# A change to a kernel

A Trainium2 kernel in Tile. Each change is traced through the code before it is run; then its result is given, and at the end why.

## The inputs

From the reference program:

~~~python
D_MODEL = 1024
BATCH = 1
SEQ = 512
DEPTH = 1
DEC_BATCH = 8
DEC_SEQ = 1
PAST_LEN = 4096
PAGE_SIZE = 128
D_POOL = D_MODEL // 2
POOL_WINDOWS = (2, 4, 8, 16)
POOL_GROUPS = len(POOL_WINDOWS)
POOL_GW = D_POOL // POOL_GROUPS
POOL_STATE = max(POOL_WINDOWS) - 1
D_RNN = D_MODEL
RNN_HEADS = 8
RNN_HD = D_RNN // RNN_HEADS
CONV_WIDTH = 4
LRU_C = 8.0
D_CHUNK = D_MODEL // 2
CHUNK = 128
CHUNK_GROUPS = 4
CHUNK_GW = D_CHUNK // CHUNK_GROUPS
N_BRANCH = 3
D_FF = 3 * D_MODEL
FFN_CONV = 3
EPS = 1e-6
IN_COLS = D_POOL + 2 * D_RNN + 2 * D_CHUNK + N_BRANCH * D_MODEL
IN_SPLITS = (D_POOL, D_POOL + D_RNN, D_POOL + 2 * D_RNN, D_POOL + 2 * D_RNN + 2 * D_CHUNK)
kernel_name = 'hybrid_pool_rglru_chunkmlp_decode_step'
_first_inputs = setup_inputs
_narrow_inputs = setup_inputs
~~~

The reference program's inputs, by name, type and shape:

~~~text
x_prompt: float32 [1, 512, 1024]
x_sample: float32 [8, 1, 1024]
state_pool: float32 [1, 8, 15, 512]
state_rnn_conv: float32 [1, 8, 3, 1024]
state_rnn_h: float32 [1, 8, 1024]
state_ffn_conv: float32 [1, 8, 2, 3072]
norm1_g: float32 [1, 1024]
w_in: float32 [1, 1024, 6656]
pool_w: float32 [1, 4, 128, 128]
pool_scale: float32 [1, 512]
rnn_conv_w: float32 [1, 4, 1024]
rnn_conv_b: float32 [1, 1024]
lru_wa: float32 [1, 8, 128, 128]
lru_ba: float32 [1, 1024]
lru_wx: float32 [1, 8, 128, 128]
lru_bx: float32 [1, 1024]
lru_lambda: float32 [1, 1024]
chunk_vnorm_g: float32 [1, 512]
chunk_ws: float32 [1, 4, 128, 128]
chunk_bs: float32 [1, 4, 128]
w_pa: float32 [1, 512, 1024]
w_pb: float32 [1, 1024, 1024]
w_pc: float32 [1, 512, 1024]
w_o: float32 [1, 1024, 1024]
norm2_g: float32 [1, 1024]
ffn_wg: float32 [1, 1024, 3072]
ffn_wu: float32 [1, 1024, 3072]
ffn_conv_w: float32 [1, 3, 3072]
ffn_conv_b: float32 [1, 3072]
ffn_wd: float32 [1, 3072, 1024]
final_norm_g: float32 [1024]
~~~

## The kernel

This version passes the check below.

~~~python
from contextlib import ExitStack
import numpy as np
import concourse.bass as bass
import concourse.tile as tile
from concourse import mybir
from concourse._compat import with_exitstack
F32 = mybir.dt.float32
F32R = mybir.dt.float32r
BF16 = mybir.dt.bfloat16
AF = mybir.ActivationFunctionType
ALU = mybir.AluOpType
PSUM = bass.MemoryType.PSUM
P = 128
D = 1024
SEQ = 512
NS = 8
T = SEQ + NS
TH = T // 2
KD = D // P
DP = 512
DC = 512
FF = 3 * D
MF = FF // P
HALF = MF // 2
KW = 6
EPS = 1e-6
WINDOWS = (2, 4, 8, 16)
T_A, T_BX, T_BG, T_U, T_V, T_GA, T_GB, T_GC = 0, 4, 12, 20, 24, 28, 36, 44
_PARAMS = [
    ("g1", 8), ("rcw", 32), ("rcb", 8), ("ba", 8), ("bx", 8), ("lam", 8), ("psc", 4), ("gv", 4),
    ("g2", 8), ("fcw", 72), ("fcb", 24), ("gf", 8), ("ws0", 4), ("bs0", 4),
]
PCOL, _o = {}, 0
for _n, _c in _PARAMS:
    PCOL[_n] = (_o, _c)
    _o += _c
NPAR = _o
S_H, S_RC, S_FF, S_PL = 0, 64, 64 + 192, 64 + 192 + 384
NSTATE = S_PL + 480
@with_exitstack
def trunk_kernel(ctx: ExitStack, tc: tile.TileContext, t: dict, o: dict):
    nc = tc.nc
    v, s, g, te = nc.vector, nc.scalar, nc.gpsimd, nc.tensor
    const = ctx.enter_context(tc.tile_pool(name="const", bufs=1))
    wp = ctx.enter_context(tc.tile_pool(name="wp", bufs=2))
    ap_ = ctx.enter_context(tc.tile_pool(name="act", bufs=1))
    pp = ctx.enter_context(tc.tile_pool(name="pp", bufs=4, space=PSUM))
    ctx.enter_context(tc.manual_schedule())
    def A(name, dt=F32, w=T):
        return ap_.tile([P, 536], dt, name=name, tag="a", bufs=NA)[:, :w]
    def PS(name):
        return pp.tile([P, 2, 512], F32, name=name, tag="ps")
    def acc(ps):
        return ps[:, :, :TH]
    def two(x):
        return x.rearrange("p (h c) -> p h c", h=2)
    def f(x):
        return x.bitcast(F32)
    xT = [A(f"x{k}") for k in range(KD)]
    par = const.tile([P, NPAR], F32, name="par")
    nc.scalar.dma_start(par, t["par"])
    sts = const.tile([P, NSTATE], F32, name="sts")
    wsT = const.tile([P, 4, P], F32, name="wsT")
    bsb = const.tile([P, 4, P], F32, name="bsb")
    def pc(n, i=0, m=1):
        c = PCOL[n][0] + i
        return par[:, c:c + m]
    class Chunk:
        def __init__(self, src, nk, nt=1, tag="", size=1024):
            self.src, self.nk, self.nt, self.tag, self.size = src, nk, nt, tag, size
            self.n = nk * nt * P
        def load(self, parts=(0, None)):
            if not hasattr(self, "raw"):
                self.raw = wp.tile([P, self.size], F32, name="raw" + self.tag, bufs=2 if self.tag else RAW)
            q = slice(parts[0] * P, parts[1] * P if parts[1] else self.n)
            nc.sync.dma_start(self.raw[:, q], self.src[:, q])
        def high(self, parts=(0, None)):
            if not hasattr(self, "h"):
                self.h = wp.tile([P, self.size], F32R, name="wh" + self.tag, bufs=2 if self.tag else HS)
            q = slice(parts[0] * P, parts[1] * P if parts[1] else self.n)
            s.activation(self.h[:, q], self.raw[:, q], AF.Copy)
        def low(self, parts=(0, None)):
            if not hasattr(self, "l"):
                self.l = wp.tile([P, self.size], F32R, name="wl" + self.tag, bufs=2 if self.tag else LS)
            q = slice(parts[0] * P, parts[1] * P if parts[1] else self.n)
            v.tensor_sub(self.l[:, q], self.raw[:, q], f(self.h[:, q]))
        def w(self, k, a=0):
            c = (k * self.nt + a) * P
            return self.h[:, c:c + P], self.l[:, c:c + P]
    def mm(ps, w, x, first, last, halves=(0, 1)):
        ops = ((w[0], x[0]), (w[0], x[1]), (w[1], x[0]))
        for n, (ww, xx) in enumerate(ops):
            for h in halves:
                te.matmul(ps[:, h, :TH], ww, xx[:, h * TH:(h + 1) * TH],
                          start=first and n == 0, stop=last and n == 2)
    now = [0.0]
    later = []
    def after(n, fn):
        later.append((now[0] + n, len(later) + done[0], fn))
    done = [0]
    def run_later(until):
        while later and min(later)[0] <= until:
            e = min(later)
            later.remove(e)
            done[0] += 1
            e[2]()
    def chain(n, fns):
        for i, fn in enumerate(fns):
            if fn:
                after(n + i, fn)
    jobs, order = [], []
    def job(parts, post, pre=None, halves=(0, 1), mid=None):
        jobs.append((parts, post, pre, halves, mid))
        for c, _, _ in parts:
            if c not in order:
                order.append(c)
    def run_jobs():
        ahead = [(LOADS, "raw", Chunk.load), (HLEAD, "h", Chunk.high), (LLEAD, "l", Chunk.low)]
        at = [0] * 3
        for n0 in [0, *range(2, len(jobs))]:
            group = jobs[n0:n0 + (2 if n0 == 0 else 1)]
            for _, _, pre, _, _ in group:
                if pre:
                    pre()
            i = max(order.index(c) for parts, *_ in group for c, _, _ in parts)
            for n, (lead, what, fn) in enumerate(ahead):
                while at[n] <= min(i + lead, len(order) - 1):
                    if not hasattr(order[at[n]], what):
                        fn(order[at[n]])
                    at[n] += 1
            pss = [PS("pj") for _ in group]
            ops = [[(c, a, X, k) for c, a, X in parts for k in range(c.nk)] for parts, *_ in group]
            for n, each in enumerate(zip(*ops)):
                for (c, a, X, k), ps, (_, _, _, halves, mid) in zip(each, pss, group):
                    if mid and mid[0] == n:
                        mid[1]()
                    mm(ps, c.w(k, a), X(k), n == 0, n == len(ops[0]) - 1, halves)
            for ps, each, (_, post, _, halves, _) in zip(pss, ops, group):
                now[0] += len(each) / 8 * len(halves) / 2
                post(ps)
                run_later(now[0] + 1e-6)
        run_later(1e9)
    def win(i):
        return Chunk(t["w_in"][i], KD)
    c_lru = [Chunk(t["lru"][i], 4, 1, "q", 512) for i in range(4)]
    c_pw = Chunk(t["pool_w"], 4, 1, "q", 512)
    ones = const.tile([P, 1], F32, name="ones")
    g.memset(ones, 1.0)
    ident = const.tile([P, P], F32, name="ident")
    g.memset(ident, 1.0)
    g.affine_select(out=ident, in_=ident, compare_op=ALU.is_equal, fill=0.0, base=0,
                    pattern=[[-1, P]], channel_multiplier=1)
    onesr = const.tile([P, P], F32R, name="onesr")
    v.tensor_copy(onesr, ones.to_broadcast([P, P]))
    small = const.tile([P, 4 * 23 + 8 * 11 + 8 * 9 + 24 * 10 + 4 * 8], F32, name="small")
    so, views = 0, {}
    for n, a, b in (("pool", 4, 23), ("rc", 8, 11), ("h", 8, 9), ("ff", 24, 10), ("cv", 4, 8)):
        views[n] = small[:, so:so + a * b].rearrange("p (a b) -> p a b", b=b)
        so += a * b
    rc = const.tile([P, 16], F32, name="rc")
    hb = const.tile([P, 16], F32, name="hb")
    sp2 = const.tile([P, 8], F32, name="sp2")
    sc = [const.tile([P, 8], F32, name=f"sc{i}") for i in range(4)]
    rst = const.tile([P, 8, NS], F32, name="rst")
    fst = const.tile([P, MF, NS], F32, name="fst")
    cx = const.tile([P, MF, NS], F32, name="cx")
    rcs = sts[:, S_RC:S_FF].rearrange("p (j r b) -> p j r b", j=8, r=3)
    ffs = sts[:, S_FF:S_PL].rearrange("p (m r b) -> p m r b", m=MF, r=2)
    pls = sts[:, S_PL:].rearrange("p (g b r) -> p g b r", g=4, b=NS)
    h0s = sts[:, S_H:S_RC].rearrange("p (j b) -> p j b", b=NS)
    def state_conv(r, n, taps, st, w, b):
        bc = lambda q: q.unsqueeze(2).to_broadcast([P, n, NS])
        for i in range(taps):
            d = r if i == 0 else cx[:, :n]
            g.tensor_tensor(d, st[:, :, i, :], bc(pc(w, i * n, n)), op=ALU.mult)
            g.tensor_tensor(r, r, d if i else bc(pc(b, 0, n)), op=ALU.add)
    def constants():
        nc.sync.dma_start(sts, t["sts"])
        nc.sync.dma_start(wsT, t["wsT"])
        nc.sync.dma_start(bsb.rearrange("p g i -> p (g i)"), t["bs"].partition_broadcast(P))
        g.iota(rc, pattern=[[1, 16]], base=1, channel_multiplier=0, allow_small_or_imprecise_dtypes=True)
        g.affine_select(out=wsT, in_=wsT, compare_op=ALU.is_ge, fill=0.0, base=0,
                        pattern=[[0, 4], [1, P]], channel_multiplier=-1)
        state_conv(rst, 8, 3, rcs, "rcw", "rcb")
        state_conv(fst, MF, 2, ffs, "fcw", "fcb")
        nc.gpsimd.dma_start(o["pool_old"], t["state_pool"][:, 1:, :])
        nc.gpsimd.dma_start(o["rconv_old"], t["state_rnn_conv"][:, 1:, :])
        nc.gpsimd.dma_start(o["ffn_old"], t["state_ffn_conv"][:, 1:, :])
    def softplus():
        lam = pc("lam", 0, 8)
        v.reciprocal(rc, rc)
        v.tensor_scalar_mul(hb, par[:, PCOL["ba"][0]:PCOL["ba"][0] + 16], 0.5)
        v.tensor_scalar_mul(sc[0], lam, -1.0)
        v.tensor_tensor(sc[1], sc[0], lam, op=ALU.max)
        s.activation(sc[2], sc[1], AF.Exp, scale=-1.0)
        v.tensor_scalar_add(sc[1], sc[2], 2.0)
        v.reciprocal(sc[3], sc[1])
        v.tensor_mul(sc[1], sc[2], sc[3])
        v.tensor_mul(sc[2], sc[1], sc[1])
        v.tensor_scalar(sc[3], sc[2], 1.0 / 17, 1.0 / 15, op0=ALU.mult, op1=ALU.add)
        for n in (13, 11, 9, 7, 5, 3, 1):
            v.tensor_mul(sc[3], sc[3], sc[2])
            v.tensor_scalar_add(sc[3], sc[3], 1.0 / n)
        v.tensor_mul(sc[3], sc[3], sc[1])
        v.tensor_scalar(sc[0], sc[0], 0.0, 2.0, op0=ALU.max, op1=ALU.mult)
        v.scalar_tensor_tensor(sp2, sc[3], 4.0, sc[0], op0=ALU.mult, op1=ALU.add)
    def hilo(x, name):
        h, l = A(name + "h", F32R), A(name + "l", F32R)
        s.activation(h, x, AF.Copy)
        v.tensor_sub(l, x, f(h))
        return h, l
    def hilos(xs, names):
        r = [(A(n + "h", F32R), A(n + "l", F32R)) for n in names]
        for x, (h, _) in zip(xs, r):
            s.activation(h, x, AF.Copy)
        for x, (h, l) in zip(xs, r):
            v.tensor_sub(l, x, f(h))
        return r
    def hilo_scaled(x, sc_, name):
        h, l = A(name + "h", F32R), A(name + "l", F32R)
        s.activation(h, x, AF.Copy, scale=sc_)
        v.scalar_tensor_tensor(l, x, sc_, f(h), op0=ALU.mult, op1=ALU.subtract)
        return h, l
    def square_add(a, x, name):
        q = A(name)
        s.activation(q, x, AF.Square)
        if a is None:
            return q
        v.tensor_add(a, a, q)
        return a
    def rstd_small(sums, d, name, c0=0, n=5, m=T // 5):
        ps = PS(name + "p")[:m, 0, :n]
        for i, sm in enumerate(sums):
            for q in range(n):
                te.matmul(ps[:, q:q + 1], sm[:, c0 + q * m:c0 + q * m + m], ones,
                          start=i + q == 0, stop=i == len(sums) - 1 and q == n - 1)
        w = [const.tile([P, 8], F32, name=f"{name}{i}")[:m, :n] for i in range(3)]
        rh, rl = [const.tile([P, 8], F32R, name=f"{name}{i}")[:m, :n] for i in "hl"]
        dg = [A(f"{name}d{i}", F32R)[:m, :n * m] for i in range(2)]
        def diag(i, x):
            v.tensor_tensor(dg[i].rearrange("p (n m) -> p n m", n=n), ident[:m, :m].unsqueeze(1).to_broadcast([m, n, m]),
                            f(x).unsqueeze(2).to_broadcast([m, n, m]), op=ALU.mult)
        v.tensor_scalar(w[0], ps, 1.0 / d, EPS, op0=ALU.mult, op1=ALU.add)
        s.activation(w[1], w[0], AF.Sqrt)
        with nc.allow_low_precision(reason="the second part makes up for it"):
            v.reciprocal(rh, w[1])
        v.tensor_mul(w[2], f(rh), f(rh))
        v.tensor_mul(w[2], w[2], w[0])
        diag(0, rh)
        v.tensor_scalar(w[2], w[2], -0.5, 0.5, op0=ALU.mult, op1=ALU.add)
        v.tensor_mul(rl, w[2], f(rh))
        diag(1, rl)
        return dg, m, n * m
    def rstd_psum(r, name):
        r, m, tot = r
        ps = PS(name + "b")
        for i, dg in enumerate(r):
            for h in range(tot // TH):
                te.matmul(ps[:, h, :TH], onesr[:m, :], dg[:, h * TH:(h + 1) * TH], start=i == 0, stop=i == 1)
        return ps
    def rstd_bcast(r, name):
        out = A(name + "r")
        s.activation(two(out), acc(rstd_psum(r, name)), AF.Copy)
        return out
    xg, xn, rs1 = [], [], []
    first = [win(T_BX + j) for j in range(8)]
    order += first[:2]
    sq1 = [None]
    def norm1_sums():
        for k in range(KD):
            sq1[0] = square_add(sq1[0], xT[k], f"xq{k}")
    def norm1_apply(ks):
        ys = [A(f"xs{k}") for k in ks]
        for y, k in zip(ys, ks):
            v.scalar_tensor_tensor(y, xT[k], pc("g1", k), rs1[0], op0=ALU.mult, op1=ALU.mult)
        xn.extend(hilos(ys, [f"xn{k}_" for k in ks]))
    hs = [None] * 8
    def lru(j, ext):
        d = {}
        def conv():
            y = A(f"bc{j}")
            d["bc"] = y
            s.activation(y[:, :SEQ], ext[:, 0:SEQ], AF.Identity, scale=pc("rcw", j), bias=pc("rcb", j))
            for r in range(1, 4):
                v.scalar_tensor_tensor(y[:, :SEQ], ext[:, r:r + SEQ], pc("rcw", 8 * r + j), y[:, :SEQ],
                                       op0=ALU.mult, op1=ALU.add)
            v.scalar_tensor_tensor(y[:, SEQ:], ext[:, 3 + SEQ:], pc("rcw", 24 + j), rst[:, j, :],
                                   op0=ALU.mult, op1=ALU.add)
            if j % 2 == 0:
                c_lru[j // 2].load()
        def split():
            d["x"] = hilo(d["bc"], f"bc{j}_")
            if j % 2 == 0:
                c_lru[j // 2].high()
                c_lru[j // 2].low()
        def gates():
            for n, off in (("r", 0), ("i", 8)):
                ps = PS("lru")
                mm(ps, c_lru[j // 2].w(2 * (j % 2) + off // 8), d["x"], True, True)
                y = A(f"{n}{j}")
                s.activation(two(y), acc(ps), AF.Tanh, scale=0.5, bias=hb[:, off + j:off + j + 1])
                d[n] = y
            th = d["r"]
            s.activation(th, th, AF.Tanh, scale=sp2[:, j:j + 1], bias=sp2[:, j:j + 1])
        def decay():
            th, u = d["r"], d["i"]
            v.scalar_tensor_tensor(u, u, 1.0, d["bc"], op0=ALU.add, op1=ALU.mult)
            q = A(f"q{j}")
            d["q"] = q
            g.tensor_scalar(th, th, 0.0, None, op0=ALU.max)
            g.tensor_scalar(q, th, 1.0, None, op0=ALU.add)
        def recip0():
            v.reciprocal(d["q"][:, :TH], d["q"][:, :TH])
        def recip1():
            v.reciprocal(d["q"][:, TH:], d["q"][:, TH:])
        def coef():
            q, u, th = d["q"], d["i"], d["r"]
            v.tensor_mul(u, u, q)
            v.tensor_mul(q, q, th)
            g.tensor_scalar(q, q, -2.0, 1.0, op0=ALU.mult, op1=ALU.add)
            roots.append((th, scan))
            if j % 2:
                for x, _ in roots:
                    s.activation(x, x, AF.Sqrt)
                chain(1, [fn for _, fn in roots])
                roots.clear()
        def scan():
            a, b, sq = d["q"], d["i"], d["r"]
            v.tensor_mul(b, b, sq)
            h = A(f"h{j}")
            hs[j] = h
            v.tensor_tensor_scan(h[:, :SEQ], a[:, :SEQ], b[:, :SEQ], 0.0, op0=ALU.mult, op1=ALU.add)
            v.tensor_mul(h[:, SEQ:], a[:, SEQ:], h0s[:, j, :])
            v.tensor_add(h[:, SEQ:], h[:, SEQ:], b[:, SEQ:])
            v.tensor_copy(views["h"][:, j, :], h[:, SEQ - 1:])
        return conv, split, None, gates, decay, recip0, recip1, coef
    roots = []
    held = {}
    def bx_raw(j, ps):
        ext = A(f"bx{j}", w=3 + T)
        g.memset(ext[:, :3], 0.0)
        s.activation(two(ext[:, 3:]), acc(ps), AF.Copy)
        held[j] = ext
    def bx_post(j, ps=None):
        if ps is None:
            ext = held.pop(j)
            v.tensor_mul(ext[:, 3:], ext[:, 3:], rs1[0])
        else:
            ext = A(f"bx{j}", w=3 + T)
            g.memset(ext[:, :3], 0.0)
            v.tensor_mul(two(ext[:, 3:]), acc(ps), two(rs1[0]))
        v.tensor_copy(views["rc"][:, j, :], ext[:, SEQ:])
        chain(max(0, int(LRU0 + LRUS * j) - now[0]), lru(j, ext))
    def bx_job(j):
        def post(ps):
            if j < 5:
                bx_raw(j, ps)
            else:
                bx_post(j, ps)
            if j == 0:
                norm1_sums()
            elif j == 3:
                rs1.append(rstd_small([sq1[0]], D, "n1"))
            elif j >= 4:
                if j == 4:
                    rs1[0] = rstd_bcast(rs1[0], "n1")
                if j < 7:
                    norm1_apply(range(3 * j - 12, min(3 * j - 9, 8)))
                after(RAWLAG, lambda: bx_post(j - 4))
                if j == 7:
                    after(RAWLAG + 0.5, lambda: bx_post(4))
        job([(first[j], 0, lambda k: xg[k])], post)
    for j in range(8):
        bx_job(j)
    ya = [None] * 4
    pd = [None] * 4
    merged = [None] * 8
    def pool_post(gi, ps):
        w = WINDOWS[gi]
        n = 15 + SEQ
        a = A(f"a{gi}", w=15 + T)
        g.memset(a[:, :15], 0.0)
        s.activation(two(a[:, 15:]), acc(ps), AF.Copy)
        x = A(f"pd{gi}")
        st = x[:, SEQ:]
        d = {}
        def sums():
            g.tensor_copy(views["pool"][:, gi, :], a[:, SEQ:])
            v.tensor_reduce(st, pls[:, gi, :, 16 - w:], axis=mybir.AxisListType.X, op=ALU.add)
            cur, k = a, 1
            while k < w:
                y = A(f"ps{gi}_{k}", w=n)
                lo = 2 * k - 1
                g.tensor_add(y[:, lo:n], cur[:, lo:n], cur[:, lo - k:n - k])
                cur, k = y, 2 * k
            d["cur"] = cur
        def means():
            cur = d["cur"]
            v.tensor_add(st, st, a[:, 15 + SEQ:])
            v.scalar_tensor_tensor(st, st, 1.0 / w, a[:, 15 + SEQ:], op0=ALU.mult, op1=ALU.subtract)
            v.scalar_tensor_tensor(x[:, :SEQ], cur[:, 15:n], 1.0 / w, a[:, 15:n], op0=ALU.mult, op1=ALU.subtract)
            v.tensor_mul(x[:, :w - 1], cur[:, 15:14 + w], rc[:, :w - 1])
            v.tensor_sub(x[:, :w - 1], x[:, :w - 1], a[:, 15:14 + w])
        def split():
            pd[gi] = hilo(x, f"pd{gi}_")
        def out():
            ps = PS("po")
            mm(ps, c_pw.w(gi), pd[gi], True, True)
            h, l = A(f"ya{gi}h", F32R), A(f"ya{gi}l", F32R)
            s.activation(two(h), acc(ps), AF.Copy, scale=pc("psc", gi))
            v.scalar_tensor_tensor(two(l), acc(ps), pc("psc", gi), two(f(h)), op0=ALU.mult, op1=ALU.subtract)
            ya[gi] = (h, l)
        chain(1, [sums, means, split, None, out])
    def pool_w():
        c_pw.load()
        c_pw.high()
        c_pw.low()
    ga = {}
    def a_job(gi):
        job([(win(T_A + gi), 0, lambda k: xn[k])], lambda ps, gi=gi: pool_post(gi, ps), pool_w if gi == 0 else None)
    def gate_jobs(i0, js, gt):
        for j in js:
            def post(ps, j=j):
                y = A("gt")
                s.activation(two(y), acc(ps), AF.Tanh, scale=0.5)
                gt[j] = y
            job([(win(i0 + j), 0, lambda k: xn[k])], post)
    def merge_jobs(c, i, X, gt, first):
        for a in range(2):
            def post(ps, j=2 * i + a):
                y = gt.pop(j)
                v.scalar_tensor_tensor(two(y), two(y), 1.0, acc(ps), op0=ALU.add, op1=ALU.mult)
                if first:
                    merged[j] = y
                else:
                    v.tensor_add(merged[j], merged[j], y)
            job([(c, a, lambda k: X[k])], post)
    def branch(i0, src, X, gt, n, lead, first):
        cs = [Chunk(src[i], 4, 2) for i in range(4)]
        gate_jobs(i0, range(n, n + lead), gt)
        for i in range(4):
            gate_jobs(i0, range(n + lead + 2 * i, min(8, n + lead + 2 * i + 2)), gt)
            merge_jobs(cs[i], i, X, gt, first)
    for gi in range(4):
        a_job(gi)
        gate_jobs(T_GA, range(sum(GA[:gi]), sum(GA[:gi + 1])), ga)
    branch(T_GA, t["w_pa"], ya, ga, sum(GA), GLEAD, True)
    vt = [None] * 4
    vst = [None]
    vtok = [None] * 4
    yc = [None] * 4
    mix = {}
    us = {}
    def v_post(k, ps):
        vt[k] = A(f"v{k}")
        s.activation(two(vt[k]), acc(ps), AF.Gelu_apprx_tanh)
        vst[0] = square_add(vst[0], vt[k], f"vq{k}")
    def vnorm_a():
        vst[0] = rstd_small([vst[0]], DC, "nv")
    def vnorm_b():
        r = rstd_bcast(vst[0], "nv")
        for k in range(4):
            v.scalar_tensor_tensor(vt[k], vt[k], pc("gv", k), r, op0=ALU.mult, op1=ALU.mult)
            v.tensor_copy(views["cv"][:, k, :], vt[k][:, SEQ:])
    def vtrans(c):
        ps = PS("vt")
        for k in range(4):
            te.transpose(ps[:, 0, k * P:(k + 1) * P], vt[k][:, c * P:(c + 1) * P], ident)
        vtok[c] = A(f"vtok{c}", w=512)
        s.activation(vtok[c], ps[:, 0, :], AF.Copy)
    def vmix(k):
        ps = PS("vm")
        for c in range(4):
            te.matmul(ps[:, 0, c * P:(c + 1) * P], vtok[c][:, k * P:(k + 1) * P], wsT[:, k, :], start=True, stop=True)
        m = A(f"mix{k}")
        v.tensor_tensor(m[:, :SEQ].rearrange("p (c i) -> p c i", c=4), ps[:, 0, :].rearrange("p (c i) -> p c i", c=4),
                        bsb[:, k:k + 1, :].to_broadcast([P, 4, P]), op=ALU.add)
        v.tensor_scalar(m[:, SEQ:], vt[k][:, SEQ:], pc("ws0", k), pc("bs0", k), op0=ALU.mult, op1=ALU.add)
        v.tensor_mul(us[k], us[k], m)
    def u_post(k, ps):
        us[k] = A(f"u{k}")
        s.activation(two(us[k]), acc(ps), AF.Gelu_apprx_tanh)
    def yc_split(k):
        yc[k] = hilo(us[k], f"yc{k}_")
    def v_last(ps):
        v_post(3, ps)
        chain(1, [
            vnorm_a, None, vnorm_b, None, lambda: (vtrans(0), vtrans(1)), lambda: (vtrans(2), vtrans(3)),
            lambda: (vmix(0), vmix(1)), lambda: (vmix(2), vmix(3), yc_split(0), yc_split(1)),
            lambda: (yc_split(2), yc_split(3)),
        ])
    for k in range(4):
        job([(win(T_V + k), 0, lambda k: xn[k])], v_last if k == 3 else lambda ps, k=k: v_post(k, ps))
    for k in range(4):
        job([(win(T_U + k), 0, lambda k: xn[k])], lambda ps, k=k: u_post(k, ps))
    branch(T_GC, t["w_pc"], yc, {}, 0, CLEAD, False)
    yb = [None] * 8
    mg = [None] * 8
    gb = {}
    def bg_post(j, ps):
        y = A(f"bg{j}")
        s.activation(two(y), acc(ps), AF.Gelu_apprx_tanh)
        v.tensor_mul(y, y, hs[j])
        yb[j] = hilo(y, f"yb{j}_")
    def pb_post(j, ps):
        y = gb[j]
        v.scalar_tensor_tensor(two(y), two(y), 1.0, acc(ps), op0=ALU.add, op1=ALU.mult)
        v.tensor_add(y, y, merged[j])
        mg[j] = hilo_scaled(y, 0.5, f"mg{j}_")
    for j in range(8):
        job([(win(T_BG + j), 0, lambda k: xn[k])], lambda ps, j=j: bg_post(j, ps))
    gate_jobs(T_GB, range(8), gb)
    for j in range(8):
        job([(Chunk(t["w_pb"][j], KD), 0, lambda k: yb[k])], lambda ps, j=j: pb_post(j, ps))
    xg2 = [None] * 8
    x1 = xT
    st2 = [None]
    def wo_post(j, ps):
        v.tensor_add(two(x1[j]), acc(ps), two(x1[j]))
        xg2[j] = hilo_scaled(x1[j], pc("g2", j), f"x1{j}_")
        st2[0] = square_add(st2[0], x1[j], f"x1q{j}")
    for j in range(8):
        job([(Chunk(t["w_o"][j], KD), 0, lambda k: mg[k])], lambda ps, j=j: wo_post(j, ps))
    rs2 = [None]
    st3 = [None, None]
    root = const.tile([P, 1], F32, name="root")
    fy = {}
    def fg_post(m, ps):
        ext = A(f"fg{m}", w=2 + T)
        g.memset(ext[:, :2], 0.0)
        if rs2[0] is None:
            s.activation(two(ext[:, 2:]), acc(ps), AF.Copy)
            return ext
        v.tensor_mul(two(ext[:, 2:]), acc(ps), two(rs2[0]))
        fg_rest(m, ext)
    def fg_rest(m, ext):
        v.tensor_copy(views["ff"][:, m, :], ext[:, SEQ:])
        y = A(f"fc{m}")
        s.activation(y[:, :SEQ], ext[:, :SEQ], AF.Identity, scale=pc("fcw", m), bias=pc("fcb", m))
        for r in range(1, 3):
            v.scalar_tensor_tensor(y[:, :SEQ], ext[:, r:r + SEQ], pc("fcw", r * MF + m), y[:, :SEQ],
                                   op0=ALU.mult, op1=ALU.add)
        v.scalar_tensor_tensor(y[:, SEQ:], ext[:, 2 + SEQ:], pc("fcw", 2 * MF + m), fst[:, m, :],
                               op0=ALU.mult, op1=ALU.add)
        s.activation(y, y, AF.Gelu_apprx_tanh)
        v.tensor_mul(y, y, rs2[0])
        fy[m] = y
    def g_post(m, ps):
        ext = fg_post(m, ps)
        if m == 0:
            held[0] = ext
            n2[0] = rstd_small([st2[0]], D, "n2")
        elif m == 1:
            rs2[0] = rstd_bcast(n2[0], "n2")
            for i, x in enumerate((held.pop(0), ext)):
                v.tensor_mul(x[:, 2:], x[:, 2:], rs2[0])
                fg_rest(i, x)
    n2 = [None]
    hh = [None] * MF
    def u2_post(m, ps):
        y = fy.pop(m)
        v.tensor_mul(two(y), acc(ps), two(y))
        hh[m] = hilo(y, f"h{m}_")
    def dn_post(p, j, ps, halves):
        if len(halves) == 2:
            v.tensor_add(two(x1[j]), acc(ps), two(x1[j]))
            if p == 1:
                if j == 0:
                    nc.scalar.dma_start(o["small"], small)
                    s.activation(root, ones, AF.Sqrt)
                st3[0] = square_add(st3[0], x1[j], f"x2q{j}")
            return
        h = halves[0]
        c = slice(h * TH, h * TH + TH)
        v.tensor_add(x1[j][:, c], ps[:, h, :TH], x1[j][:, c])
        q = A(f"x2q{j}{h}")
        v.tensor_mul(q[:, c], x1[j][:, c], x1[j][:, c])
        if j < 7:
            v.tensor_add(st3[0][:, c], st3[0][:, c], q[:, c])
        else:
            st3[1] = q
            if h == 1:
                last(1, sums(1))
    def sums(h):
        return rstd_small([st3[0], st3[1]], D, f"n3{h}", h * TH, 4, TH // 4)
    def last(h, r):
        ps = rstd_psum(r, f"n3{h}")
        c = slice(h * TH, h * TH + TH)
        for i, (j0, n) in enumerate(YG):
            y = A(f"y{h}{j0}", w=n * TH).rearrange("p (n c) -> p n c", n=n)
            for j in range(j0, j0 + n):
                v.scalar_tensor_tensor(y[:, j - j0, :], x1[j][:, c], pc("gf", j), ps[:, 0, :TH],
                                       op0=ALU.mult, op1=ALU.mult)
            (nc.sync if i % 2 == 0 else nc.scalar).dma_start(o["y"][:, j0:j0 + n, c], y)
    for p in range(2):
        for i in range(HALF // 2):
            for m in (p * HALF + 2 * i, p * HALF + 2 * i + 1):
                job([(Chunk(t["wg"][m], KD), 0, lambda k: xg2[k])], lambda ps, m=m: g_post(m, ps))
            for m in (p * HALF + 2 * i, p * HALF + 2 * i + 1):
                job([(Chunk(t["wu"][m], KD), 0, lambda k: xg2[k])], lambda ps, m=m: u2_post(m, ps))
        cs = [[(Chunk(t["wd"][p, j, q], KW), 0, lambda k, o=p * HALF + q * KW: hh[o + k]) for q in range(2)]
              for j in range(8)]
        n = 8 if p == 0 else 6
        for js, halves in ((range(n), (0, 1)), (range(n, 8), (0,)), (range(n, 8), (1,))):
            for j in js:
                mid = (TAIL, lambda: n2.append(sums(0))) if halves == (1,) and j == 6 else None
                mid = (0, lambda: last(0, n2.pop())) if halves == (1,) and j == 7 else mid
                job(cs[j], lambda ps, p=p, j=j, halves=halves: dn_post(p, j, ps, halves), None, halves, mid)
    warm = const.tile([P, 1], F32, name="warm")
    s.activation(warm, ones, AF.Gelu_apprx_tanh)
    wz = const.tile([P, 512], BF16, name="wz")
    v.memset(wz, 0.0)
    ps = PS("warm")
    for _ in range(WARM):
        te.matmul(ps[:, 0, :], wz[:, :P], wz, start=True, stop=True)
    c0, c1 = order[:2]
    for k in range(KD):
        nc.sync.dma_start(xT[k], t["x"][:, k, :])
        if k % 2 == 0:
            c0.load((k, k + 2))
            c1.load((k, k + 2))
    for k in range(KD):
        h, l = A(f"xg{k}_h", F32R), A(f"xg{k}_l", F32R)
        s.activation(h, xT[k], AF.Copy, scale=pc("g1", k))
        if k % 2 == 0:
            for c in (c0, c1):
                c.high((k, k + 2))
        v.scalar_tensor_tensor(l, xT[k], pc("g1", k), f(h), op0=ALU.mult, op1=ALU.subtract)
        if k % 2 == 0:
            for c in (c0, c1):
                c.low((k, k + 2))
        xg.append((h, l))
    after(1, constants)
    after(4, softplus)
    run_jobs()
NA, RAW, HS, LS, LOADS, HLEAD, LLEAD = 60, 4, 5, 4, 3, 3, 2
LRU0, LRUS, GLEAD, CLEAD = 8, 3.25, 6, 4
TAIL = 4
WARM = 9
YG = ((0, 1), (1, 2), (3, 2), (5, 2), (7, 1))
GA = (1, 1, 0, 0)
RAWLAG = 1
_SMALL = 4 * 23 + 8 * 11 + 8 * 9 + 24 * 10 + 4 * 8
_OUTS = {
    "y": (P, KD, T), "small": (P, _SMALL), "pool_old": (NS, 14, DP), "rconv_old": (NS, 2, D), "ffn_old": (NS, 1, FF),
}
def _layout(w):
    w = {k: np.asarray(a) for k, a in w.items()}
    con = np.ascontiguousarray
    def feat(a):
        return np.moveaxis(a.reshape(*a.shape[:-1], -1, P), -1, 0)
    def cols(a, nk, cw):
        n = a.shape[1] // cw
        return con(a.reshape(nk, P, n, cw).transpose(2, 1, 0, 3).reshape(n, P, nk * cw))
    x = np.concatenate([w["x_prompt"][0], w["x_sample"][:, 0]], 0)
    r = {"x": con(x.T.reshape(KD, P, T).transpose(1, 0, 2))}
    r["w_in"] = cols(w["w_in"][0], KD, P)
    r["w_pa"] = cols(w["w_pa"][0], 4, 2 * P)
    r["w_pb"] = cols(w["w_pb"][0], KD, P)
    r["w_pc"] = cols(w["w_pc"][0], 4, 2 * P)
    r["w_o"] = cols(w["w_o"][0], KD, P)
    r["wg"] = cols(w["ffn_wg"][0], KD, P)
    r["wu"] = cols(w["ffn_wu"][0], KD, P)
    wd = w["ffn_wd"][0].reshape(2, 2, KW, P, 8, P)
    r["wd"] = con(wd.transpose(0, 4, 1, 3, 2, 5).reshape(2, 8, 2, P, KW * P))
    lru = np.stack([w["lru_wa"][0], w["lru_wx"][0]])
    r["lru"] = con(lru.reshape(2, 4, 2, P, P).transpose(1, 3, 2, 0, 4).reshape(4, P, 512))
    r["pool_w"] = con(w["pool_w"][0].transpose(1, 0, 2).reshape(P, 512))
    r["wsT"] = con(w["chunk_ws"][0].transpose(2, 0, 1))
    r["bs"] = con(w["chunk_bs"][0].reshape(512))
    spread = lambda a: np.broadcast_to(a[None], (P, 4))
    r["par"] = con(np.concatenate([
        feat(w["norm1_g"][0]), feat(w["rnn_conv_w"][0]).reshape(P, 32), feat(w["rnn_conv_b"][0]),
        feat(w["lru_ba"][0]), feat(w["lru_bx"][0]), feat(w["lru_lambda"][0]), feat(w["pool_scale"][0]),
        feat(w["chunk_vnorm_g"][0]), feat(w["norm2_g"][0]), feat(w["ffn_conv_w"][0]).reshape(P, 72),
        feat(w["ffn_conv_b"][0]), feat(w["final_norm_g"]), spread(w["chunk_ws"][0][:, 0, 0]),
        spread(w["chunk_bs"][0][:, 0]),
    ], 1))
    sp, sr, sh, sf = (w[n][0] for n in ("state_pool", "state_rnn_conv", "state_rnn_h", "state_ffn_conv"))
    r["sts"] = con(np.concatenate([
        feat(sh).transpose(0, 2, 1).reshape(P, 64), feat(sr).transpose(0, 3, 2, 1).reshape(P, 192),
        feat(sf).transpose(0, 3, 2, 1).reshape(P, 384), feat(sp).transpose(0, 3, 1, 2).reshape(P, 480),
    ], 1))
    r["state_pool"], r["state_rnn_conv"], r["state_ffn_conv"] = con(sp), con(sr), con(sf)
    return r
def _results(r):
    y = r["y"].transpose(2, 1, 0).reshape(T, D)
    out, so = {}, 0
    for n, a, b in (("pool", 4, 23), ("rc", 8, 11), ("h", 8, 9), ("ff", 24, 10), ("cv", 4, 8)):
        q = r["small"][:, so:so + a * b].reshape(P, a, b)
        out[n] = q.transpose(2, 1, 0).reshape(b, a * P)
        so += a * b
    def state(n, rows, old):
        q = out[n]
        new = np.concatenate([r[old], q[rows:, None, :]], 1) if old else q[rows:]
        return q[None, None, :rows], new[None]
    pool = state("pool", 15, "pool_old")
    rconv = state("rc", 3, "rconv_old")
    ffn = state("ff", 2, "ffn_old")
    con = np.ascontiguousarray
    return tuple(con(a) for a in (
        y[None, :SEQ], y[SEQ:, None], *pool, *rconv, out["h"][None, :1], out["h"][None, 1:], *ffn,
        out["cv"][None, :, None, :],
    ))
def kernel(**inputs):
    import concourse.bacc as _bacc
    import concourse.tile as _tile
    from concourse.bass_utils import run_bass_kernel_spmd as _run
    nc = _bacc.Bacc("TRN2", target_bir_lowering=False, num_devices=1)
    arrays = {f"in_{n}": a for n, a in _layout(inputs).items()}
    t = {n[3:]: nc.dram_tensor(n, a.shape, F32, kind="ExternalInput").ap() for n, a in arrays.items()}
    o = {n: nc.dram_tensor(f"out_{n}", shape, F32, kind="ExternalOutput").ap() for n, shape in _OUTS.items()}
    with _tile.TileContext(nc) as tc:
        trunk_kernel(tc, t, o)
    r = _run(nc, [arrays], core_ids=[0])
    return _results({n: r.results[0][f"out_{n}"] for n in _OUTS})
~~~

## The check

Each version is built for the chip and then run in the instruction-level simulator with its race detector on. The run must end, and the outputs must be finite and agree with the reference within bounds. A version can fail by a data race, a semaphore race, a deadlock, NaN or inf, wrong values, a read of memory that it has not written, or a refusal by the build. The simulator fills memory that was never written with NaN and refuses most reads of bytes that still belong to an earlier tile. Tile gives a tile its slot at its first write; tiles of one tag take their slots in the order in which the code first writes them, while other ready work may be reordered; a deadlock over slots is found when the kernel is built.

## Change 1, to the kernel above

~~~diff
--- before.py
+++ after.py
@@ -158,8 +158,7 @@
         views[n] = small[:, so:so + a * b].rearrange("p (a b) -> p a b", b=b)
         so += a * b
     rc = const.tile([P, 16], F32, name="rc")
-    hb = const.tile([P, 16], F32, name="hb")
-    sp2 = const.tile([P, 8], F32, name="sp2")
+    sp4 = const.tile([P, 8], F32, name="sp4")
     sc = [const.tile([P, 8], F32, name=f"sc{i}") for i in range(4)]
     rst = const.tile([P, 8, NS], F32, name="rst")
     fst = const.tile([P, MF, NS], F32, name="fst")
@@ -189,7 +188,6 @@
     def softplus():
         lam = pc("lam", 0, 8)
         v.reciprocal(rc, rc)
-        v.tensor_scalar_mul(hb, par[:, PCOL["ba"][0]:PCOL["ba"][0] + 16], 0.5)
         v.tensor_scalar_mul(sc[0], lam, -1.0)
         v.tensor_tensor(sc[1], sc[0], lam, op=ALU.max)
         s.activation(sc[2], sc[1], AF.Exp, scale=-1.0)
@@ -202,8 +200,8 @@
             v.tensor_mul(sc[3], sc[3], sc[2])
             v.tensor_scalar_add(sc[3], sc[3], 1.0 / n)
         v.tensor_mul(sc[3], sc[3], sc[1])
-        v.tensor_scalar(sc[0], sc[0], 0.0, 2.0, op0=ALU.max, op1=ALU.mult)
-        v.scalar_tensor_tensor(sp2, sc[3], 4.0, sc[0], op0=ALU.mult, op1=ALU.add)
+        v.tensor_scalar(sc[0], sc[0], 0.0, 4.0, op0=ALU.max, op1=ALU.mult)
+        v.scalar_tensor_tensor(sp4, sc[3], 8.0, sc[0], op0=ALU.mult, op1=ALU.add)
     def hilo(x, name):
         h, l = A(name + "h", F32R), A(name + "l", F32R)
         s.activation(h, x, AF.Copy)
@@ -298,16 +296,15 @@
                 ps = PS("lru")
                 mm(ps, c_lru[j // 2].w(2 * (j % 2) + off // 8), d["x"], True, True)
                 y = A(f"{n}{j}")
-                s.activation(two(y), acc(ps), AF.Tanh, scale=0.5, bias=hb[:, off + j:off + j + 1])
+                s.activation(two(y), acc(ps), AF.Sigmoid, bias=pc("bx" if off else "ba", j))
                 d[n] = y
             th = d["r"]
-            s.activation(th, th, AF.Tanh, scale=sp2[:, j:j + 1], bias=sp2[:, j:j + 1])
+            s.activation(th, th, AF.Tanh, scale=sp4[:, j:j + 1])
         def decay():
             th, u = d["r"], d["i"]
-            v.scalar_tensor_tensor(u, u, 1.0, d["bc"], op0=ALU.add, op1=ALU.mult)
+            v.scalar_tensor_tensor(u, u, 2.0, d["bc"], op0=ALU.mult, op1=ALU.mult)
             q = A(f"q{j}")
             d["q"] = q
-            g.tensor_scalar(th, th, 0.0, None, op0=ALU.max)
             g.tensor_scalar(q, th, 1.0, None, op0=ALU.add)
         def recip0():
             v.reciprocal(d["q"][:, :TH], d["q"][:, :TH])
@@ -422,14 +419,14 @@
         for j in js:
             def post(ps, j=j):
                 y = A("gt")
-                s.activation(two(y), acc(ps), AF.Tanh, scale=0.5)
+                s.activation(two(y), acc(ps), AF.Sigmoid)
                 gt[j] = y
             job([(win(i0 + j), 0, lambda k: xn[k])], post)
     def merge_jobs(c, i, X, gt, first):
         for a in range(2):
             def post(ps, j=2 * i + a):
                 y = gt.pop(j)
-                v.scalar_tensor_tensor(two(y), two(y), 1.0, acc(ps), op0=ALU.add, op1=ALU.mult)
+                v.tensor_mul(two(y), acc(ps), two(y))
                 if first:
                     merged[j] = y
                 else:
@@ -485,7 +482,7 @@
     def v_last(ps):
         v_post(3, ps)
         chain(1, [
-            vnorm_a, None, vnorm_b, None, lambda: (vtrans(0), vtrans(1)), lambda: (vtrans(2), vtrans(3)),
+            vnorm_a, None, vnorm_b, None, None, lambda: (vtrans(0), vtrans(1)), lambda: (vtrans(2), vtrans(3)),
             lambda: (vmix(0), vmix(1)), lambda: (vmix(2), vmix(3), yc_split(0), yc_split(1)),
             lambda: (yc_split(2), yc_split(3)),
         ])
@@ -504,9 +501,9 @@
         yb[j] = hilo(y, f"yb{j}_")
     def pb_post(j, ps):
         y = gb[j]
-        v.scalar_tensor_tensor(two(y), two(y), 1.0, acc(ps), op0=ALU.add, op1=ALU.mult)
+        v.tensor_mul(two(y), acc(ps), two(y))
         v.tensor_add(y, y, merged[j])
-        mg[j] = hilo_scaled(y, 0.5, f"mg{j}_")
+        mg[j] = hilo(y, f"mg{j}_")
     for j in range(8):
         job([(win(T_BG + j), 0, lambda k: xn[k])], lambda ps, j=j: bg_post(j, ps))
     gate_jobs(T_GB, range(8), gb)
@@ -607,7 +604,7 @@
                 mid = (0, lambda: last(0, n2.pop())) if halves == (1,) and j == 7 else mid
                 job(cs[j], lambda ps, p=p, j=j, halves=halves: dn_post(p, j, ps, halves), None, halves, mid)
     warm = const.tile([P, 1], F32, name="warm")
-    s.activation(warm, ones, AF.Gelu_apprx_tanh)
+    s.activation(warm, ones, AF.Exp)
     wz = const.tile([P, 512], BF16, name="wz")
     v.memset(wz, 0.0)
     ps = PS("warm")
@@ -634,7 +631,7 @@
     after(4, softplus)
     run_jobs()
 NA, RAW, HS, LS, LOADS, HLEAD, LLEAD = 60, 4, 5, 4, 3, 3, 2
-LRU0, LRUS, GLEAD, CLEAD = 8, 3.25, 6, 4
+LRU0, LRUS, GLEAD, CLEAD = 8, 3.4, 6, 4
 TAIL = 4
 WARM = 9
 YG = ((0, 1), (1, 2), (3, 2), (5, 2), (7, 1))
~~~

### Trace

1. The hunks, in order.
 - Const pool: `hb` [P,16] and `sp2` [P,8] go, `sp4` [P,8] comes.
 - `softplus`: the `hb` write goes; the factors become 4.0 and 8.0, with output `sp4`.
 - `lru.gates`/`decay`: Sigmoid with bias from `par`, Tanh with scale `sp4`, `u*2*bc`, and the clamp at 0 on `th` is removed.
 - `gate_jobs`, `merge_jobs`, `pb_post`: Sigmoid, plain `tensor_mul`, and `hilo` in place of `hilo_scaled(..., 0.5)`.
 - `v_last`: one more `None`, so every function from `vtrans(0)` on runs one unit later. This touches PSUM tag "ps" and SBUF tag "a".
 - `warm` uses Exp.
 - `LRUS` goes from 3.25 to 3.4, which moves the `lru(j)` chains (tag "a").

2. Do the decay values survive? With S = softplus(-lam), `sc[3]` ends as atanh(e/(2+e)), half of log1p(e). Hence `8*sc[3] + 4*max(-lam,0)` = 4S. The old argument was 2S·(tanh(z/2)+1) = 4S·sigmoid(z), and the new one is 4S·sigmoid(z). The value `t` is the same, and a = (1-t)/(1+t) = exp(-8S·r). Closed.

3. Can the missing clamp put a negative number into Sqrt? Sigmoid is at least 0 and 4S is at least 0, so `th` is at least 0 up to table error, and the denominator stays near 1 or above. The old form subtracted nearly equal values when tanh was near -1; the new form does not. Nothing found.

4. Input gate and merges: `(u*2.0)*bc` equals the old `(tanh+1)*bc`. For the branches, the old sum carried 2·sigmoid per branch and 0.5 at the end. Now each of `merge_jobs` (both branches) and `pb_post` carries sigmoid alone, and `hilo` applies no factor. The factors agree in all three places.

5. Names and operands: `hb` was read only in `gates`, `sp2` likewise, and both readers changed. `pc("bx" if off else "ba", j)` is a [P,1] column of `par`, which the first `dma_start` writes. `sp4` is written by `softplus` at time 4, and the first `gates` runs at 8+3 = 11. A [128,1] pointer scale and bias are legal for ACTIVATE, by the Trainium skill's page "ScalarE: Activation LUTs". `tensor_mul(two(y), acc(ps), two(y))` has one PSUM input, within the one allowed to VectorE by the PSUM page. `warm` reads the memset `ones`.

6. Clock of `run_jobs`: `now` rises 1 per eight-chunk job and 0.5 per merge of four.
 - bx jobs end at 8. The a jobs with two gates end at 14, and six gates end at 20.
 - Eight merges end at 24, V ends at 28, U ends at 32.
 - Branch C gates 0..3 post at 33, 34, 35, 36, and gates 4, 5 at 37, 38. The first merge follows 38.

7. Is `yc` ready for that merge? `v_last` runs at 28, and function i runs at 29+i. The list is now `vnorm_a` 29, `vnorm_b` 31, vtrans(0,1) 34, vtrans(2,3) 35, vmix(0,1) 36, vmix(2,3) with split(0,1) 37, split(2,3) 38. The post at 38 calls `run_later(38+1e-6)`, so `yc[2]`, `yc[3]` exist before the merge. Just in time; no `None` is indexed.

8. The `lru` starts `int(8 + 3.4*j)`: 8, 11, 14, 18, 21, 25, 28, 31 (before: 8, 11, 14, 17, 21, 24, 27, 30). Within a chain: conv s, split s+1, gates s+3, decay s+4, coef s+7; the pair's scans come one after the odd coef. Scans: 19, 26, 33, 39. `bg_post(0)` reads `hs[0]` at 45 and `bg_post(7)` at 52, so all `hs` exist. This closes for order.

9. Do both delays still fit `bufs=NA` = 60 slots of tag "a"? A tile occupies a slot from its first write to its last reader. Standing tiles: `xT` 8 (read in `wo_post`) and `xn` 16 (read by BG and GB jobs), giving 24. `merged` adds 8 after 24, read in `pb_post`.
 - An `lru` chain holds 1 (ext or bc), then 3 (bc plus its two parts, later r, i, q), then 1 (h). An even j keeps 3 until its partner's scan.
 - Time 19: 24, gates 7, `ya` with the last `pd` parts 8, chains 14; the split, output and scan of that time keep it at 58 or less.
 - Time 31: 24 + 8 + `vt` 4 + `us` 3 + `dg` 2 + chains 14 = 55; the transient r, i of `gates` make 57.
 - Time 33: 24 + 8 + 4 + 4 + gt 1 + chains 16 = 57. Fits.

10. Times 34 to 36. After the scans at 33 the chains hold h0..h5 = 6, r, i, q of j = 6 = 3, and 3 for j = 7: 12 in all.
 - Time 34: 24 + 8 + `vt` 4 + `us` 4 + gt 2 + 12 = 54; vtok 2 and the transient gates tiles reach 58, then 56.
 - Time 35: gt 3 makes 57; `vtok[2]`, `vtok[3]` make 59. `decay` of 7 swaps bc for q, so still 59.
 - Time 36: the post writes gt[3] first, making 60: `xT` 8, `xn` 16, `merged` 8, h 6, j6 3, j7 3, `vt` 4, `us` 4, gt 4, `vtok` 4.

11. Then `run_later` emits `vmix(0)`. Its `m = A(f"mix{k}")` is first written by `v.tensor_tensor(m[:, :SEQ]...`, a 61st tile. Can any of the 60 be free by then?
 - `vt[0]` is read two lines later by `v.tensor_scalar(m[:, SEQ:], vt[k]...`. The other `vt` serve `vmix(1..3)`.
 - `vtok` is read by every later `vmix`, `us` by `v.tensor_mul(us[k], us[k], m)`.
 - gt 0..3 are read by merges after 38, r/i/q of 6 and 7 by coef 38 and scans 39, h by `bg_post`.
 - `xT`, `xn`, `merged` are read later still.

 Every release follows an instruction emitted after this write; the first releases sit behind it on the same VectorE queue, so likely nothing frees the slot in time.

12. Does the same count agree with the passing code? There vmix(0,1) ran at 35, before gt[3]: 24 + 8 + 4 + 4 + 3 + 4 + 12 = 59, and `mix0` was the 60th. It fits exactly; after it `vt[0]` and `mix0` free slots. The added `None` alone lets gt[3] in ahead of `mix0`. The `LRUS` change does not lower the 12, since scans 6 and 7 come at 39.

13. Weighing: the arithmetic, names, operand rules and the `yc` timing close. The slot count does not: in code order, 61 live tiles in tag "a" at the first write of `mix0`. The forecast is a deadlock over slots, found when the kernel is built.

Verdict before the run: it deadlocks (chance of passing: 5 in 100).

### Result

The version deadlocked.

~~~text
DeadlockException: Deadlock detected!
Tile raw_3203 (needed by I-3204, InstDMACopy from kernel.py::76) is waiting for a slot of tag 'raw' (without tag= or offset=, a tile's tag is its name) of pool 'wp' (bufs=4); all of that tag's slots are held by raw_2907, raw_2983, raw_3067, raw_3137.
Tile mix0_2970 (needed by I-2971, InstTensorTensor from kernel.py::473) is waiting for a slot of tag 'a' of pool 'act' (bufs=60); all of that tag's slots are held by gt_1095, gt_1344, gt_1430, gt_1508, gt_1589, gt_1671, gt_1750, gt_2724, gt_2788, gt_2885, gt_2962, gt_943, h0_1690, h1_1754, h2_2192, h3_2259, h4_2728, h5_2825, i6_2576, i7_2807, q6_2663, q7_2891, r6_2567, r7_2798, u0_2409, u1_2499, u2_2557, u3_2655, v0_2108, v1_2181, v2_2252, v3_2319, vtok0_2815, vtok1_2822, vtok2_2898, vtok3_2905, x0_69, x1_70, x2_71, x3_72, x4_73, x5_74, x6_75, x7_76, xn0_h_580, xn0_l_581, xn1_h_582, xn1_l_583, [cut]
Tile vm_3050 (needed by I-3051, InstMatmult from kernel.py::471) is waiting for a slot of tag 'ps' of pool 'pp' (bufs=4); all of that tag's slots are held by pj_2989, vm_2965, vm_2974, vm_3041.
If the tiles on a line above must be live at the same time, raise bufs= for their tag or give some of them another tag.
  line 710, in kernel: with _tile.TileContext(nc) as tc:
~~~

## Trying a fix

Steps 10 to 12 found it: `mix0_2970` is the 61st tile of tag 'a' (bufs=60), behind `gt_2962`, the post at 36. The holder list is cut. The extra `None` in `v_last` is at fault; removing it puts `vmix(0)` at 35, before that gate tile.

~~~diff
--- before.py
+++ after.py
@@ -483,5 +483,5 @@
         v_post(3, ps)
         chain(1, [
-            vnorm_a, None, vnorm_b, None, None, lambda: (vtrans(0), vtrans(1)), lambda: (vtrans(2), vtrans(3)),
+            vnorm_a, None, vnorm_b, None, lambda: (vtrans(0), vtrans(1)), lambda: (vtrans(2), vtrans(3)),
             lambda: (vmix(0), vmix(1)), lambda: (vmix(2), vmix(3), yc_split(0), yc_split(1)),
             lambda: (yc_split(2), yc_split(3)),
~~~

At 34, `vtok[3]` reaches 60; the scan of j = 5 frees its r before writing h5, so 60 holds and then drops to 58. At 35, gt[2] makes 59 and `mix0` 60, after which `vt[0]` and `mix0` free slots. Later counts stay below 60. `LRUS` 3.4 leaves no spare slot, and the sigmoid values past this point are untested; both are modest risks. Chance of passing: 88 in 100.

The patched version passed the check.

The run confirms the cause and the forecast: with the `None` gone the build orders every slot and the outputs pass, though nothing ran on a chip. It does not measure the counts at 34 and 35. The patch cures the fault for the check. It gives up only the extra unit of delay before `vtrans(0)`; the sigmoid rewrite and `LRUS` 3.4 stay.

## Why change 1 failed

The rule, from the given build rules and the message, is that first writes of a tag follow code order; a slot frees only after its tile's last access. In the first passing kernel the order protected these lines: `vmix(0)` came before the fourth branch C gate, so `mix0` took the last slot and the two instructions after its first write then freed the slots of `vt[0]` and `mix0`.

On a chip. The build stops while the instructions are being ordered, so no program exists and nothing reaches a chip.

The trace in hindsight. The trace's forecast was right, and steps 10 to 12 decided it.

Step 8 is false in "The pair's scans come one after the odd coef": `chain(1, ...)` puts the second scan two after, so the pairs fall at 19/20, 26/27, 33/34 and 39/40. Step 10 is false in "After the scans at 33 the chains hold h0..h5": h5 comes at 34, so before that scan the chains hold 14, not 12, with base 56, not 54. Step 9's "An even j keeps 3 until its partner's scan" carries the same slip: the even j scans one unit before its partner, and it is the odd j that keeps three for that unit. Step 12 is false in "scans 6 and 7 come at 39": they come at 39 and 40. Step 11 has the same slip in "coef 38 and scans 39": the scan of j = 7 comes at 40. None of these alters the count of 60 at 36.

To carry over. When a callback in a clocked chain is moved, list the live tiles of each tag that it writes at the new time, with every post that now runs before it, and compare with `bufs`, checking whether any holder's last access precedes the new first write.
